# A change to a kernel

A Trainium2 kernel in Tile for eight cores. Each change is traced through the code before it is run; then its result is given, and at the end why.

## The inputs

From the reference program:

~~~python
D_MODEL = 1024
BATCH = 1
SEQ = 128
DEPTH = 1
DEC_BATCH = 1
DEC_SEQ = 512
PAST_LEN = 256
GRID_W = 64
POS_BASE = 10000.0
EPS = 1e-6
HG_HEADS = 4
HG_DK = 128
HG_DV = 128
HG_WIDTH = HG_HEADS * HG_DV
HG_CHUNK = 16
SG_GROUPS = 4
SG_WIDTH = 512
SG_GROUP_DIM = SG_WIDTH // SG_GROUPS
SG_CHUNK = 128
POOL_WINDOWS = (2, 4, 8, 16)
POOL_WIDTH = 512
POOL_GROUP_DIM = POOL_WIDTH // len(POOL_WINDOWS)
N_BRANCH = 3
IN_COLS = 5 * HG_WIDTH + 2 * SG_WIDTH + POOL_WIDTH + N_BRANCH * D_MODEL
D_FF = 2816
CONV_WIDTH = 3
N_MOD = 6
kernel_name = "hybrid_hgrn2_sgmlp_pool_diffusion_step"
_drawn_inputs = setup_float32
def setup_float32(seed: int = 0) -> dict:
    key = jax.random.key(0)
    ks = jax.random.split(key, 32)
    f32 = jnp.float32
    nrm = lambda k, shape, s: jax.random.normal(k, shape, f32) * s
    D = D_MODEL
    return {
        'x_prompt': nrm(ks[0], (BATCH, SEQ, D), 1.0),
        'x_sample': nrm(ks[1], (DEC_BATCH, DEC_SEQ, D), 1.0),
        'c': nrm(ks[2], (DEC_BATCH, D), 1.0),
        'state_hgrn': nrm(ks[3], (DEC_BATCH, DEPTH, 2, HG_HEADS, HG_DK, HG_DV), 0.5),
        'c_ctx': nrm(ks[4], (D,), 1.0),
        'norm_mix': 1.0 + nrm(ks[5], (DEPTH, D), 0.05),
        'norm_ffn': 1.0 + nrm(ks[6], (DEPTH, D), 0.05),
        'w_ada': nrm(ks[7], (DEPTH, D, N_MOD * D), 0.5 * D ** -0.5),
        'b_ada': nrm(ks[8], (DEPTH, N_MOD * D), 0.02),
        'w_in': nrm(ks[9], (DEPTH, D, IN_COLS), D ** -0.5),
        'lb_logits': nrm(ks[10], (DEPTH, 2, HG_WIDTH), 0.5),
        'hg_norm': 1.0 + nrm(ks[11], (DEPTH, HG_DV), 0.05),
        'w_branch_hg': nrm(ks[12], (DEPTH, HG_WIDTH, D), HG_WIDTH ** -0.5),
        'w_branch_sg': nrm(ks[13], (DEPTH, SG_WIDTH, D), SG_WIDTH ** -0.5),
        'w_branch_pool': nrm(ks[14], (DEPTH, POOL_WIDTH, D), POOL_WIDTH ** -0.5),
        'w_out': nrm(ks[15], (DEPTH, D, D), D ** -0.5),
        'sg_norm': 1.0 + nrm(ks[16], (DEPTH, SG_WIDTH), 0.05),
        'sg_w': nrm(ks[17], (DEPTH, SG_GROUPS, SG_CHUNK, SG_CHUNK), SG_CHUNK ** -0.5),
        'sg_b': 1.0 + nrm(ks[18], (DEPTH, SG_GROUPS, SG_CHUNK), 0.1),
        'pool_w': nrm(ks[19], (DEPTH, len(POOL_WINDOWS), POOL_GROUP_DIM, POOL_GROUP_DIM), POOL_GROUP_DIM ** -0.5),
        'pool_scale': 1.0 + nrm(ks[20], (DEPTH, POOL_WIDTH), 0.1),
        'ffn_up': nrm(ks[21], (DEPTH, D, 2 * D_FF), D ** -0.5),
        'ffn_conv_w': nrm(ks[22], (DEPTH, CONV_WIDTH, 2 * D_FF), CONV_WIDTH ** -0.5),
        'ffn_conv_b': nrm(ks[23], (DEPTH, 2 * D_FF), 0.02),
        'ffn_down': nrm(ks[24], (DEPTH, D_FF, D), D_FF ** -0.5),
        'final_norm': 1.0 + nrm(ks[25], (D,), 0.05),
    }
def setup_float32(seed=0):
    import zlib
    import numpy as np
    out = dict(_drawn_inputs(seed))
    spreads = {}
    factors = {'state_hgrn': 25.202,
     'norm_ffn': 4.078,
     'hg_norm': 8.0,
     'sg_norm': 8.0,
     'sg_b': 5.271,
     'pool_scale': 4.014,
     'ffn_conv_b': 8.0}
    for name, (base, spread) in spreads.items():
        noise = np.random.default_rng([zlib.crc32(name.encode()), seed]).standard_normal(out[name].shape)
        drawn = base * np.exp(spread * noise) if base else spread * noise
        out[name] = __import__('jax').numpy.asarray(drawn.astype(out[name].dtype))
    for name, factor in factors.items():
        out[name] = (out[name] * factor).astype(out[name].dtype)
    return out
def setup_inputs():
    return {k: jnp.asarray(v).astype(jnp.bfloat16) for k, v in setup_float32(0).items()}
~~~

## The kernel

This version passes the check below. Parts that the changes do not touch are left out, as marked.

~~~python
import numpy as np
import ml_dtypes
import concourse.bass as bass
from concourse import mybir
F32 = mybir.dt.float32
BF = mybir.dt.bfloat16
U16 = mybir.dt.uint16
AF = mybir.ActivationFunctionType
ALU = mybir.AluOpType
G8 = [list(range(8))]
D = 1024
EPS = 1e-6
NLEV = 7
def input_shard_spec():
    return {}
def _consts():
    bf = ml_dtypes.bfloat16
    t = np.arange(128)
    s_, t_ = np.meshgrid(t, t, indexing="ij")
    T = np.zeros((NLEV + 2, 128, 128), np.float32)
    M = np.zeros((6, 128, 32), np.uint16)
    for lv in range(NLEV):
        B = 128 >> lv
        m = (t_ // B) * B + B // 2 - 1
        right = (t_ % B) >= B // 2
        T[lv] = np.where(right, (s_ > m) & (s_ <= t_), (s_ > t_) & (s_ <= m))
    T[NLEV] = s_ <= t_
    T[NLEV + 1] = s_ > t_
    u, v = np.meshgrid(np.arange(32), np.arange(32), indexing="ij")
    for n, B in enumerate((32, 16, 8, 4, 2)):
        M[n] = np.tile((u // B == v // B) & (u % B < B // 2) & (v % B >= B // 2), (4, 1))
    M[5] = np.tile(u == v, (4, 1))
# ... lines 33 to 43 left out
        def full(n):
            a = np.zeros((n, n), np.float32)
            for q in range(n):
                lo, hi = max(q - w // 2, 0), min(q + w // 2, n)
                a[lo:hi, q] = 1.0 / (hi - lo)
                a[q, q] -= 1.0
            return a
# ... lines 51 to 59 left out
        per.append(np.concatenate(cols, axis=1))
    return np.stack(per).astype(np.uint16), pos
def kernel(tc, ins, outs):
# ... lines 63 to 67 left out
    sp = nc.sync.partition_id()
    vp = nc.vector.partition_id()
    V, A, P, T = nc.vector, nc.scalar, nc.gpsimd, nc.tensor
    NT, NM = (NLEV + 2) * 128, 6 * 32
    SET6 = "natural_log_exp_and_others"
    def dep(a, b, sync=False):
        tc.add_manual_dep(a.ins, b.ins.name, mybir.DependencyInfo(
            mybir.DependencyClass.Sync if sync else mybir.DependencyClass.NoSync, mybir.DependencyReason.DATA),
            reason="order")
    last = {}
    def load(out, in_, after=None, eng=None):
        eng = eng or nc.sync
        i = eng.dma_start(out=out, in_=in_)
        if id(eng) in last:
            dep(i, last[id(eng)])
        last[id(eng)] = i
        if after is not None:
            dep(i, after, True)
        return i
    import contextlib
    st = contextlib.ExitStack()
    with st:
        cp = st.enter_context(tc.sbuf_pool(name="const", bufs=1))
        wp = st.enter_context(tc.sbuf_pool(name="wts", bufs=1))
        wk = st.enter_context(tc.sbuf_pool(name="work", bufs=1))
# ... lines 93 to 96 left out
        xo = p0.tile([80, D], BF, name="xo")
        pos_t = p0.tile([80, D], BF, name="pos_t")
        rowsA = cp.tile([16, 128], BF, name="rowsA")
        idt = cp.tile([128, 128], BF, name="idt")
# ... lines 101 to 107 left out
        pre6 = A.preload_act_table_set(SET6)
        dep(pre6, last[id(nc.scalar)])
        wada_v = ins["w_ada"][0].rearrange("(k p) c -> p k c", p=128)
        wadaA = wp.tile([128, 8, 256], BF, name="wadaA")
        load(wadaA[:], wada_v[:, :, bass.ds(sp * 256, 256)])
        badaA = cp.tile([1, 256], BF, name="badaA")
        load(badaA[:], ins["b_ada"][:, bass.ds(sp * 256, 256)])
        rows = cp.tile([64, 128], BF, name="rows")
        RO = {}
# ... lines 117 to 123 left out
        NR = r0
        win = ins["w_in"][0].rearrange("(k p) c -> p k c", p=128)
        wf = wp.tile([128, 8, 128], BF, name="wf")
        wq = wp.tile([128, 8, 128], BF, name="wq")
        wi = wp.tile([128, 8, 320], BF, name="wi")
        wg = wp.tile([128, 8, 512], BF, name="wg")
# ... lines 130 to 132 left out
        CA = cp.tile([128, NT + NM + 128 + 768], U16, name="CA")
# ... lines 134 to 139 left out
        ones = cp.tile([128, 128], BF, name="ones")
        V.memset(ones[:], 1.0)
        eps = cp.tile([128, 1], F32, name="eps")
        V.memset(eps[:], EPS)
        def gather(src, dst, pat="R p f -> S p R f"):
            with tc.collective(replica_groups=G8, shared_outs=[dst], sems=1) as cc:
                inc = cc.remote_dma_broadcast_einops(dst, src, remote_sem=cc.sems[0], repeat=pat)
                cc.wait_inc(cc.sems[0], inc, acquire=[dst])
        def a2a(src, dst, pat="R p S f -> S p R f"):
            with tc.collective(replica_groups=G8, shared_outs=[dst], sems=1) as cc:
                inc = cc.remote_dma_broadcast_einops(dst, src, remote_sem=cc.sems[0], rearrange=pat)
                cc.wait_inc(cc.sems[0], inc, acquire=[dst])
        def bc(ap, n):
            return ap.unsqueeze(2).to_broadcast([ap.shape[0], ap.shape[1], n])
        vec = cp.tile([128, 64], F32, name="vec")
        hT_own = None
        xT = wk.tile([128, 8, 80], F32, name="xT")
        hT = wk.tile([128, 8, 640], BF, name="hT", tag="hT")
        cw = cp.tile([128, 6, 4], F32, name="cw")
        wsT = cp.tile([128, 128], BF, name="wsT")
        bcol = cp.tile([128, 1], F32, name="bcol")
        modA = wk.tile([128, 2, 8, 2], F32, name="modA")
        modB = wk.tile([128, 4, 8, 2], F32, name="modB")
        sc = wk.tile([128, 8, 2], BF, name="sc")
        A1 = wk.tile([128, 8, 2], F32, name="A1")
        xf = wk.tile([80, D], BF, name="xf")
        xgr = [p0.tile([128, 8, 328 - 8 * h], BF, name=f"xg{h}") for h in range(2)]
        xgs = [t[:, :, 0:320].rearrange("p r (k t) -> p r k t", k=4) for t in xgr]
        xhTs = [wk.tile([128, 328 - 8 * h], BF, name=f"xhT{h}") for h in range(2)]
        with tc.psum_pool(name="ps0", bufs=1) as ps0:
            pr = ps0.tile([128, 16], BF, name="pr")
            T.transpose(pr[:], rowsA[:], idt[:16, :16])
            vc = wk.tile([128, 16], F32, name="vc")
            ivc = V.tensor_copy(vc[:], pr[:])
            ec = wk.tile([128, 16], F32, name="ec")
# ... lines 175 to 183 left out
            sq = p0.tile([80, D], BF, name="sq")
            ss = wk.tile([80, 1], F32, name="ss")
# ... lines 186 to 189 left out
            xh = p0.tile([80, D], BF, name="xh")
            pm = ps0.tile([128, 2, 2], F32, name="pm")
# ... lines 192 to 198 left out
            for h in range(2):
                V.tensor_scalar(xh[:, h * 512:h * 512 + 512], xf[:, h * 512:h * 512 + 512], ss[:], None, op0=ALU.mult)
                px = ps0.tile([128, 4, 80], BF, name=f"px{h}")
# ... lines 202 to 205 left out
            pv = ps0.tile([128, 64], BF, name="pv")
            i_ = T.transpose(pv[:, :NR], rows[:NR, :], idt[:NR, :NR])
            dep(i_, ipx)
            wt0 = ps0.tile([128, 512], F32, name="wt0")
# ... lines 210 to 229 left out
            s0 = cp.tile([128, 128], BF, name="s0")
# ... lines 231 to 236 left out
            wadaB = wp.tile([128, 8, 512], BF, name="wadaB")
            sgw = cp.tile([128, 128], BF, name="sgw")
            load(sgw[:], ins["sg_w"][0][bass.ds(hs, 1), :, :].rearrange("a t s -> t (a s)"))
            rows2 = cp.tile([1, 128], BF, name="rows2")
            load(rows2[:], ins["sg_b"][0][bass.ds(hs, 1), :])
            vgain = cp.tile([128, 64], BF, name="vgain")
            load(vgain[:], ins["sg_norm"][0][bass.ds(sp * 64, 64)].partition_broadcast(128))
            crows = cp.tile([4, 704], BF, name="crows")
# ... lines 245 to 250 left out
        p2 = s2.enter_context(tc.sbuf_pool(name="p2", bufs=1, reuse_waits="tile"))
        o_snd = wk.tile([128, 8, 80], BF, name="o_snd")
        o_rcv = wk.tile([128, 8, 80], BF, name="o_rcv")
        sg_snd = wk.tile([64, 8, 80], BF, name="sg_snd")
        sg_rcv = wk.tile([64, 8, 80], BF, name="sg_rcv")
        pz_snd = wk.tile([128, 8, 2, 80], BF, name="pz_snd")
        pz_rcv = wk.tile([128, 8, 2, 80], BF, name="pz_rcv")
        P.memset(pz_snd[64:128, :, 1, :], 0.0)
        g_snd = wk.tile([128, 3, 8, 80], BF, name="g_snd")
        thg = wk.tile([128, 3, 8, 80], BF, name="thg")
        hgate = wk.tile([128, 4, 80], F32, name="hgate")
        merged = wk.tile([128, 8, 80], BF, name="merged")
        A2 = wk.tile([128, 8, 2], F32, name="A2")
        wsg = wb.tile([64, 8, D], BF, name="wsg")
        wpl = wb.tile([64, 8, 128], BF, name="wpl")
        wbp = wb.tile([128, 4, D], BF, name="wbp")
        wbh = wb.tile([128, 4, D], BF, name="wbh")
        wo = wb.tile([128, 8, D], BF, name="wo")
        wu = wp.tile([128, 8, 2, 352], BF, name="wu")
        wd = wp.tile([128, 3, D], BF, name="wd")
        with tc.psum_pool(name="psX", bufs=1) as psX, tc.psum_pool(name="psB", bufs=2) as psB:
            zf = psX.tile([128, 5, 128], F32, name="zf", tag="x")
            zqs = psB.tile([128, 512], F32, name="zqs", tag="w")
            zqp = psB.tile([128, 128], F32, name="zqp", tag="w")
# ... lines 275 to 286 left out
            eq = p2.tile([128, 640], F32, name="eq")
# ... lines 288 to 290 left out
            e = p2.tile([128, 5, 128], F32, name="e")
# ... lines 292 to 295 left out
            L = p2.tile([128, 5, 128], F32, name="L")
            A.activation(L[:], e[:], AF.Ln, bias=1.0)
            Lb = p2.tile([128, 5, 128], BF, name="Lb")
            iLb = V.tensor_copy(Lb[:], L[:])
            f = p2.tile([128, 5, 128], F32, name="f")
            A.activation(f[:], L[:], AF.Exp, scale=-1.0)
            ktok = p2.tile([128, 5, 128], BF, name="ktok")
            V.tensor_tensor(ktok[:], e[:], f[:], op=ALU.mult)
            A.activation(eq[:], eq[:], AF.Exp, scale=-1.0)
            PM = p2.tile([128, 2, 640], BF, name="PM")
            q1 = vp % 2
            def slot(e_, lo, hi):
                return PM[:, bass.ds(e_, 1), lo:hi].rearrange("p a t -> p (a t)")
            for src, lo, hi in ((zqs, 0, 512), (zqp, 512, 640)):
                V.scalar_tensor_tensor(slot(1 - q1, lo, hi), src[:], float(128 ** -0.5), eq[:, lo:hi], op0=ALU.mult, op1=ALU.mult)
            pk = psB.tile([128, 5, 128], BF, name="pk", tag="w")
# ... lines 312 to 314 left out
            Eall = p2.tile([128, NLEV + 1, 640], BF, name="Eall")
            Ev = []
            for l0, l1 in ((0, 4), (4, 8)):
                Dp = psB.tile([128, 4, 128], F32, name="Dp", tag="d")
# ... lines 319 to 324 left out
            Wc = p2.tile([128, 5, 32], BF, name="Wc")
            V.memset(Wc[:], 0.0)
            def blocks(dst, g0, g1):
                for j in range(5):
                    for b in range(4):
                        c0 = j * 128 + b * 32
                        T.matmul(dst[b * 32:b * 32 + 32, j, :], lhsT=g0[:, c0:c0 + 32], rhs=g1[:, c0:c0 + 32], start=True, stop=True)
            X = psX.tile([128, 5, 128], F32, name="X", tag="x")
            for lv in range(NLEV):
                B = 128 >> lv
                Dp = psB.tile([128, 4, 128], F32, name="Dp", tag="d")
                for j in range(4):
                    T.matmul(Dp[:, j, :], lhsT=Lb[:, j, :], rhs=Tt[:, lv, :], start=True, stop=True)
                E = Eall[:, lv, :]
# ... lines 339 to 349 left out
                else:
                    W = psB.tile([128, 5, 32], F32, name="W", tag="w")
                    blocks(W, Gt, Gt)
                    V.copy_predicated(Wc[:], Mt[:, lv - 2, :].unsqueeze(1).to_broadcast([128, 5, 32]), W[:])
                if lv == 1:
                    Dp = psB.tile([128, 4, 128], F32, name="Dp", tag="d")
                    for j in range(4):
                        T.matmul(Dp[:, j, :], lhsT=Tt[:, NLEV + 1, :], rhs=Lb[:, j, :], start=True, stop=True)
                    kend = p2.tile([128, 5, 128], BF, name="kend")
                    A.activation(Eall[:, NLEV, 0:512], Dp[:].rearrange("p j t -> p (j t)"), AF.Exp, scale=-1.0)
                    V.tensor_tensor(kend[:].rearrange("p j t -> p (j t)"), Eall[:, NLEV, :], ktok[:].rearrange("p j t -> p (j t)"), op=ALU.mult)
                    pdc = psB.tile([128, 5, 2], F32, name="pdc", tag="w")
                    for j in range(5):
                        T.matmul(pdc[:, j, :], lhsT=Lb[:, j, :], rhs=ones[:, 0:2], start=True, stop=True)
                    dec = p2.tile([128, 10], F32, name="dec")
                    A.activation(dec[:], pdc[:].rearrange("p j s -> p (j s)"), AF.Exp, scale=-1.0)
                if lv == 4:
                    Dp = psB.tile([128, 4, 128], F32, name="Dp", tag="d")
                    for j in range(4):
                        T.matmul(Dp[:, j, :], lhsT=Lb[:, j, :], rhs=Tt[:, NLEV, :], start=True, stop=True)
                    qpre = p2.tile([128, 4, 128], BF, name="qpre")
                    A.activation(qpre[:], Dp[:], AF.Exp, scale=-1.0)
                    V.tensor_tensor(qpre[:].rearrange("p j t -> p (j t)"), qpre[:].rearrange("p j t -> p (j t)"), slot(1 - q1, 0, 512), op=ALU.mult)
                if lv == 2:
                    W = psB.tile([128, 5, 32], F32, name="W", tag="w")
                    blocks(W, PM[:, 0, :], PM[:, 1, :])
                    V.copy_predicated(Wc[:], Mt[:, 5, :].unsqueeze(1).to_broadcast([128, 5, 32]), W[:])
                    Ssb = p2.tile([128, 5, 128], BF, name="Ssb")
# ... lines 378 to 380 left out
            itok = p2.tile([128, 5, 128], BF, name="itok")
            ztok = p2.tile([128, 5, 192], BF, name="ztok")
            for j0, j1 in ((0, 4), (4, 5)):
                zi = psB.tile([128, 4, 128], F32, name="zi", tag="f")
# ... lines 385 to 388 left out
            for j0, j1 in ((0, 2), (2, 4), (4, 5)):
                zi = psB.tile([128, 2, 192], F32, name="zu", tag="f")
# ... lines 391 to 394 left out
            U = psB.tile([128, 4, 128], F32, name="U", tag="d")
            for j in range(4):
                T.matmul(U[:, j, :], lhsT=kend[:, j, :], rhs=itok[:, j, :], start=True, stop=True)
            Up = psB.tile([128, 128], F32, name="Up", tag="w")
            iU = T.matmul(Up[:], lhsT=kend[:, 4, :], rhs=itok[:, 4, :], start=True, stop=True)
            Sall = p2.tile([128, 4, 128], F32, name="Sall")
            tp = [q1 * 3, q1 + 1, 2 - q1, q1 * (-3) + 3]
            def dsl(t, e_):
                return t[:, bass.ds(e_, 1), :].rearrange("p a v -> p (a v)")
# ... lines 404 to 408 left out
            Sb = p2.tile([128, 4, 128], BF, name="Sb")
            V.tensor_copy(Sb[:], Sall[:])
            oT = psX.tile([128, 5, 128], F32, name="oT", tag="x")
# ... lines 412 to 416 left out
            sfin = wk.tile([128, 128], BF, name="sfin")
            V.tensor_copy(sfin[:], Up[:])
            uv = p2.tile([128, 5, 128], BF, name="uv")
# ... lines 420 to 423 left out
            vsq = p2.tile([128, 5, 64], F32, name="vsq")
            V.tensor_tensor(vsq[:], uv[:, :, 64:128], uv[:, :, 64:128], op=ALU.mult)
            vss = p2.tile([128, 5], F32, name="vss")
            V.tensor_reduce(vss[:], vsq[:], axis=mybir.AxisListType.X, op=ALU.add)
            vssa = p2.tile([128, 8, 5], F32, name="vssa")
            gather(vss[:], vssa[:])
            a2a(o_snd[:], o_rcv[:])
            pws = psB.tile([128, 128], BF, name="pws", tag="w")
            T.transpose(pws[:], sgw[:], idt[:])
            V.tensor_copy(wsT[:], pws[:])
            pb = psB.tile([128, 2], F32, name="pb", tag="w")
            T.matmul(pb[:], lhsT=rows2[:], rhs=ones[0:1, 0:2], start=True, stop=True)
            V.tensor_copy(bcol[:], pb[:, 0:1])
            ppl = psX.tile([64, 5, 128], F32, name="ppl", tag="x")
# ... lines 438 to 445 left out
            V.tensor_copy(pz_snd[0:64, :, 1, :].rearrange("p r (j i) -> p j r i", j=5), ppl[:].rearrange("p j (r i) -> p j r i", r=8))
            px2 = psB.tile([128, 8, 80], BF, name="px2", tag="w")
# ... lines 448 to 452 left out
            sp_o, mins = {}, []
            def gate_matmul(m):
                pe_, dv_, ac_ = {3: (None, None, None), 2: (None, "vr", "vre"), 0: ("psg", "sg", "vre"), 1: (None, "sg", "vre")}[m]
                zs = psB.tile([128, 512], F32, name="zs", tag="d")
                zp = psB.tile([128, 128], F32, name="zp", tag="f")
                for k in range(8):
                    lw = wg[:, k, m * 128:(m + 1) * 128]
                    T.matmul(zs[:], lhsT=lw, rhs=hT[:, k, 0:512], start=k == 0, stop=k == 7)
                    i_ = T.matmul(zp[:], lhsT=lw, rhs=hT[:, k, 512:640], start=k == 0, stop=k == 7)
                    if pe_ and k == 7:
                        dep(i_, sp_o[pe_])
                tg = p2.tile([128, 640], F32, name="tg", bufs=2)
                i_ = A.activation(tg[:, 0:512], zs[:], AF.Exp, scale=-1.0)
                dep(i_, pre6)
                if ac_:
                    dep(i_, sp_o[ac_])
                i_ = A.activation(tg[:, 512:640], zp[:], AF.Exp, scale=-1.0)
                dep(i_, pre6)
                tgs.append(i_)
                i_ = V.tensor_scalar(tg[:], tg[:], float(2.0 ** 60), None, op0=ALU.min)
                mins.append(i_)
                if dv_:
                    dep(i_, sp_o[dv_])
                A.activation(tg[:], tg[:], AF.Ln, bias=1.0)
                return zs, zp, tg
            def spread(t):
                return (t[:, 0:512].rearrange("p (j r i) -> p j r i", j=4, r=8), t[:, 512:640].rearrange("p (r i) -> p r i", r=8))
            tgs = []
            zs, zp, tg = gate_matmul(3)
            A.activation(tg[:], tg[:], AF.Exp, scale=-1.0)
            tv, tpv = spread(tg)
            V.tensor_tensor(pz_snd[:, :, 0, 0:64].rearrange("p r (j i) -> p j r i", j=4), tv,
                            zs[:].rearrange("p (j r i) -> p j r i", j=4, r=8), op=ALU.mult)
            ipz = V.tensor_tensor(pz_snd[:, :, 0, 64:80], tpv, zp[:].rearrange("p (r i) -> p r i", r=8), op=ALU.mult)
            a2a(pz_snd[:].rearrange("p r m t -> p r (m t)"), pz_rcv[:].rearrange("p r m t -> p r (m t)"))
            def spatial():
                vr = p2.tile([128, 5], F32, name="vr")
                sp_o["vr"] = V.tensor_reduce(vr[:], vssa[:].rearrange("p r j -> p j r"), axis=mybir.AxisListType.X, op=ALU.add)
                i0 = A.activation(vr[:], vr[:], AF.Ln, scale=1.0 / 512, bias=eps[:])
                dep(i0, pre6)
                sp_o["vre"] = A.activation(vr[:], vr[:], AF.Exp, scale=-0.5)
                vn = p2.tile([128, 5, 64], BF, name="vn")
                for j in range(5):
                    V.scalar_tensor_tensor(vn[:, j, :], uv[:, j, 64:128], vr[:, j:j + 1], vgain[:], op0=ALU.mult, op1=ALU.mult)
                pmx = psB.tile([128, 320], F32, name="pmx", tag="w")
                T.matmul(pmx[:], lhsT=wsT[:], rhs=vn[:].rearrange("p j c -> p (j c)"), start=True, stop=True)
                osg = p2.tile([128, 5, 64], BF, name="osg")
                V.scalar_tensor_tensor(osg[:], pmx[:].rearrange("p (j c) -> p j c", j=5), bcol[:], uv[:, :, 0:64], op0=ALU.add, op1=ALU.mult)
                psg = psB.tile([64, 5, 128], BF, name="psg", tag="w")
                for j in range(5):
                    sp_o["psg"] = T.transpose(psg[:, j, :], osg[:, j, :], idt[:])
                sp_o["sg"] = V.tensor_copy(sg_snd[:].rearrange("p r (j i) -> p j r i", j=5), psg[:].rearrange("p j (r i) -> p j r i", r=8))
                a2a(sg_snd[:], sg_rcv[:])
            spatial()
            for m in (2, 0, 1):
                zs, zp, tg = gate_matmul(m)
                tv, tpv = spread(tg)
                A.activation(g_snd[:, m, :, 0:64].rearrange("p r (j i) -> p j r i", j=4), tv, AF.Exp, scale=-1.0)
                A.activation(g_snd[:, m, :, 64:80], tpv, AF.Exp, scale=-1.0)
                a2a(g_snd[:, m], thg[:, m])
            hh = wk.tile([128, 1], F32, name="hh")
            V.tensor_copy(hh[:], vec[:, RO["hgn"]:RO["hgn"] + 1])
            V.tensor_scalar(hgate[:], pz_rcv[:].rearrange("p (h e) m t -> p h e m t", e=2)[:, :, 0, 0, :], hh[:], None, op0=ALU.mult)
            load(wpl[:], ins["pool_w"][0].rearrange("g (a c) d -> c (g a) d", c=64), after=Ev[0])
            wov = ins["w_out"][0].rearrange("(r c) d -> c r d", c=128)
            wbpv = ins["w_branch_pool"][0].rearrange("(r c) d -> c r d", c=128)
            wbhv = ins["w_branch_hg"][0].rearrange("(r c) d -> c r d", c=128)
            wsgv = ins["w_branch_sg"][0].rearrange("(r c) d -> c r d", c=64)
            load(wbp[:], wbpv, after=Ev[0])
            load(wbh[:], wbhv, after=Ev[2])
            load(wsg[:, 0:4, :], wsgv[:, 0:4, :], after=Ev[4])
            load(wsg[:, 4:8, :], wsgv[:, 4:8, :], after=Ev[6])
            badaB = cp.tile([1, 512], BF, name="badaB")
            load(badaB[:], ins["b_ada"][:, bass.ds(sp * 512 + 2048, 512)])
            for q in range(2):
                load(wadaB[:, q * 4:q * 4 + 4, :], wada_v[:, q * 4:q * 4 + 4, bass.ds(sp * 512 + 2048, 512)], after=(ipz, mins[1])[q])
            for q in range(2):
                load(wo[:, q * 2:q * 2 + 2, :], wov[:, q * 2:q * 2 + 2, :], after=(sp_o["sg"], mins[3])[q])
        s2.close()
        s3 = contextlib.ExitStack()
        p3 = s3.enter_context(tc.sbuf_pool(name="p3", bufs=1, reuse_waits="tile"))
        CH = ((0, 48), (48, 80))
        x1c = [wk.tile([128, 8, hi - lo], F32, name=f"x1{n}") for n, (lo, hi) in enumerate(((0, 49), (48, 80)))]
        h2c = [wk.tile([128, 8, hi - lo], BF, name=f"h2o{n}") for n, (lo, hi) in enumerate(((0, 49), (48, 80)))]
        h2g = [wk.tile([128, 8, 8, hi - lo], BF, name=f"h2g{n}") for n, (lo, hi) in enumerate(((0, 49), (48, 80)))]
        with tc.psum_pool(name="psC", bufs=2) as psC:
            pp1 = psC.tile([128, 4, 80], F32, name="pp1", tag="s")
            for g in range(4):
                for a in range(2):
                    T.matmul(pp1[:, g, :], lhsT=wpl[:, 2 * g + a, :], rhs=pz_rcv[0:64, 2 * g + a, 1, :], start=a == 0, stop=a == 1)
            pool_o = p3.tile([128, 4, 80], BF, name="pool_o")
            i_ = V.tensor_tensor(pool_o[:], pp1[:], bc(vec[:, RO["psc"]:RO["psc"] + 4], 80), op=ALU.mult)
            macc = p3.tile([128, 2, 320], BF, name="macc")
            def branch(gi, kt, lhs, rhs):
                pb_ = psC.tile([128, 2, 512], F32, name="pb_", tag="big", bufs=3)
                for b in range(2):
                    for m in range(4):
                        for k in range(kt):
                            M_ = b * 4 + m
                            T.matmul(pb_[:, b, m * 80:(m + 1) * 80], lhsT=lhs(k, M_), rhs=rhs(k), start=k == 0, stop=k == kt - 1)
                th = thg[:, gi].rearrange("p (b m) t -> p b (m t)", b=2)
                return pb_[:, :, 0:320], th
            pbp, th = branch(2, 4, lambda k, m: wbp[:, k, m * 128:(m + 1) * 128], lambda k: pool_o[:, k, :])
            paces = [V.tensor_tensor(macc[:], th, pbp, op=ALU.mult)]
            osum = p3.tile([128, 4, 80], F32, name="osum")
            ov = o_rcv[:].rearrange("p (h e) t -> p h e t", e=2)
            V.tensor_tensor(osum[:], ov[:, :, 0, :], ov[:, :, 1, :], op=ALU.add)
            osq = p3.tile([128, 320], BF, name="osq")
            A.activation(osq[:], osum[:].rearrange("p h t -> p (h t)"), AF.Square)
            pss = psC.tile([128, 320], F32, name="pss", tag="s")
            T.matmul(pss[:], lhsT=ones[:], rhs=osq[:], start=True, stop=True)
            ors = p3.tile([128, 320], F32, name="ors")
            A.activation(ors[:], pss[:], AF.Ln, scale=1.0 / 128, bias=eps[:])
            A.activation(ors[:], ors[:], AF.Exp, scale=-0.5)
            V.tensor_tensor(osum[:], osum[:], hgate[:], op=ALU.mult)
            on = p3.tile([128, 4, 80], BF, name="on")
            i_ = V.tensor_tensor(on[:].rearrange("p h t -> p (h t)"), osum[:].rearrange("p h t -> p (h t)"), ors[:], op=ALU.mult)
            for q in (2, 3):
                load(wo[:, q * 2:q * 2 + 2, :], wov[:, q * 2:q * 2 + 2, :], after=i_)
            pbh, th = branch(0, 4, lambda k, m: wbh[:, k, m * 128:(m + 1) * 128], lambda k: on[:, k, :])
            mt = p3.tile([128, 2, 320], BF, name="mt")
            paces.append(V.tensor_tensor(mt[:], th, pbh, op=ALU.mult))
            V.tensor_tensor(macc[:], macc[:], mt[:], op=ALU.add)
            pbs, th = branch(1, 8, lambda k, m: wsg[:, k, m * 128:(m + 1) * 128], lambda k: sg_rcv[:, k, :])
            V.tensor_tensor(mt[:], th, pbs, op=ALU.mult)
            V.tensor_tensor(merged[:].rearrange("p (b m) t -> p b (m t)", b=2), macc[:], mt[:], op=ALU.add)
            wuv = ins["ffn_up"][0].rearrange("(k p) (a c) -> p k a c", p=128, a=2)
            for q in range(2):
                for a in range(2):
                    load(wu[:, q * 4:q * 4 + 4, a, :], wuv[:, q * 4:q * 4 + 4, a, bass.ds(sp * 352, 352)], after=paces[q])
            pmB = psC.tile([128, 4, 2], F32, name="pmB", tag="s")
            for m in range(4):
                for k in range(8):
                    T.matmul(pmB[:, m, :], lhsT=wadaB[:, k, m * 128:m * 128 + 128], rhs=sc[:, k, :], start=k == 0, stop=False)
                T.matmul(pmB[:, m, :], lhsT=badaB[:, m * 128:m * 128 + 128], rhs=ones[0:1, 0:2], start=False, stop=True)
            modB_own = wk.tile([128, 8], F32, name="modB_own")
# ... lines 589 to 591 left out
            pc = psC.tile([128, 6, 4], BF, name="pc", tag="s")
            for a in range(2):
                for m in range(3):
                    w = 128 if m < 2 else 96
                    T.transpose(pc[:w, a * 3 + m, :], crows[:, a * 352 + m * 128:a * 352 + m * 128 + w], idt[:4, :4])
# ... lines 597 to 599 left out
            po = [psC.tile([128, 4, 80], F32, name=f"po{b}", tag="s") for b in range(2)]
# ... lines 601 to 604 left out
            for n, (lo, hi) in enumerate(((0, 49), (48, 80))):
                x1, h2o, w = x1c[n], h2c[n], hi - lo
                parts = [(lo, min(hi, 64), 1)] + ([(64, hi, 0)] if hi > 64 else [])
                sq_ = p3.tile([128, 8, w], BF, name=f"sqa{n}")
                xn = p3.tile([128, 8, w], F32, name=f"xn{n}")
# ... lines 610 to 618 left out
                p_ = psC.tile([128, w], F32, name=f"pa{n}", tag="s")
                for k in range(8):
                    laststat = T.matmul(p_[:], lhsT=ones[:], rhs=sq_[:, k, :], start=k == 0, stop=k == 7)
                r_ = p3.tile([128, w], F32, name=f"ra{n}")
                A.activation(r_[:], p_[:], AF.Ln, scale=1.0 / D, bias=eps[:])
# ... lines 624 to 628 left out
        sall = wk.tile([128, 8, 128], BF, name="sall")
# ... lines 630 to 633 left out
        UW = (385, 258)
        h2n = [lt.tile([128, 8, UW[n]], BF, name=f"h2n{n}") for n in range(2)]
# ... lines 636 to 649 left out
        acts = [[lt.tile([128, (384, 257)[n]], BF, name=f"act{n}{m}") for m in range(3)] for n in range(2)]
        y_snd = [lt.tile([128, 8, 8, hi - lo], BF, name=f"ysnd{n}") for n, (lo, hi) in enumerate(CH)]
        y_rcv = [lt.tile([128, 8, 8, hi - lo], BF, name=f"yrcv{n}") for n, (lo, hi) in enumerate(CH)]
        fos = [lt.tile([hi - lo, D], BF, name=f"fo{n}") for n, (lo, hi) in enumerate(CH)]
        falls = [lt.tile([hi - lo, 8, D], BF, name=f"fall{n}") for n, (lo, hi) in enumerate(CH)]
        with tc.psum_pool(name="psD", bufs=2) as psD, tc.psum_pool(name="psE", bufs=1) as psE:
            def up(n):
                for m in range(3):
                    w = 128 if m < 2 else 96
                    cvs = []
                    for a in range(2):
                        U = psD.tile([128, UW[n]], F32, name="U", tag=f"u{a}")
# ... lines 662 to 672 left out
                        L_ = (384, 257)[n]
                        ci = a * 3 + m
                        cv = lt.tile([128, L_], F32, name=f"cv{a}{n}", bufs=2)
                        cb = lt.tile([128, L_], BF if a else F32, name=f"cb{a}{n}", bufs=2)
# ... lines 677 to 685 left out
                    sl = lt.tile([128, (384, 257)[n]], BF, name=f"sl{n}", bufs=2)
# ... lines 687 to 689 left out
            def down(n, m0, m1):
                for M_ in range(m0, m1):
                    y = psD.tile([128, 384], F32, name="y", tag="y" if n == 0 else ("y", "u0", "u1")[M_ % 3], **({"bufs": 3} if n == 0 or M_ % 3 == 0 else {}))
# ... lines 693 to 711 left out
            def total(n):
                lo, hi = CH[n]
                w = hi - lo
                y2 = psE.tile([128, 8, w], F32, name=f"y2{n}", tag="y2")
                for r in range(8):
                    pe_last[n] = T.matmul(y2[:].rearrange("p m t -> p (m t)"), lhsT=idt[:], rhs=y_rcv[n][:, r].rearrange("p m t -> p (m t)"),
                             start=r == 0, stop=r == 7)
                return y2
            def final(n, y2):
                lo, hi = CH[n]
                w = hi - lo
                x2 = lt.tile([128, 8, w], F32, name=f"x2{n}")
                V.tensor_tensor(x2[:], y2[:], x1c[n][:, :, 0:w], op=ALU.add)
                xb2 = lt.tile([128, 8, w], BF, name=f"xb2{n}")
                V.tensor_tensor(xb2[:], x2[:], bc(vec[:, RO["fin"]:RO["fin"] + 8], w), op=ALU.mult)
                sq_ = lt.tile([128, 8, w], BF, name=f"sqf{n}")
                A.activation(sq_[:], x2[:], AF.Square)
                p_ = psD.tile([w, 1], F32, name=f"pq{n}", tag="y", bufs=3)
                for k in range(8):
                    ipq = T.matmul(p_[:], lhsT=sq_[:, k, :], rhs=ones[:, 0:1], start=k == 0, stop=k == 7)
                pf = psE.tile([w, D], BF, name=f"pf{n}", tag="y2")
# ... lines 733 to 735 left out
                r3 = lt.tile([w, 1], F32, name=f"r3{n}")
# ... lines 737 to 749 left out
            wtile = psE.tile([128, 512], F32, name="wtile", tag="y2")
# ... lines 751 to 770 left out
~~~

## The check

Each version is built for the chip and then run in the instruction-level simulator with its race detector on. The run must end, and the outputs must be finite and agree with the reference within bounds. A version can fail by a data race, a semaphore race, a deadlock, NaN or inf, wrong values, a read of memory that it has not written, or a refusal by the build. The simulator fills memory that was never written with NaN and refuses most reads of bytes that still belong to an earlier tile. Tile gives a tile its slot at its first write; tiles of one tag take their slots in the order in which the code first writes them, while other ready work may be reordered; a deadlock over slots is found when the kernel is built.

## Change 1, to the kernel above

~~~diff
--- before.py
+++ after.py
@@ -253,9 +253,9 @@
         o_rcv = wk.tile([128, 8, 80], BF, name="o_rcv")
         sg_snd = wk.tile([64, 8, 80], BF, name="sg_snd")
         sg_rcv = wk.tile([64, 8, 80], BF, name="sg_rcv")
-        pz_snd = wk.tile([128, 8, 2, 80], BF, name="pz_snd")
-        pz_rcv = wk.tile([128, 8, 2, 80], BF, name="pz_rcv")
-        P.memset(pz_snd[64:128, :, 1, :], 0.0)
+        pz_snd = wk.tile([128, 8, 128], BF, name="pz_snd")
+        pz_rcv = wk.tile([128, 8, 128], BF, name="pz_rcv")
+        P.memset(pz_snd[64:128, :, 48:128], 0.0)
         g_snd = wk.tile([128, 3, 8, 80], BF, name="g_snd")
         thg = wk.tile([128, 3, 8, 80], BF, name="thg")
         hgate = wk.tile([128, 4, 80], F32, name="hgate")
@@ -378,6 +378,15 @@
                     V.tensor_tensor(Ssb[:], X[:], causal.unsqueeze(1).to_broadcast([128, 5, 128]), op=ALU.mult)
             for b in range(4):
                 V.tensor_copy(Ssb[b * 32:b * 32 + 32, :, b * 32:b * 32 + 32], Wc[b * 32:b * 32 + 32, :, :])
+            load(wpl[:], ins["pool_w"][0].rearrange("g (a c) d -> c (g a) d", c=64), after=Ev[0])
+            wov = ins["w_out"][0].rearrange("(r c) d -> c r d", c=128)
+            wbpv = ins["w_branch_pool"][0].rearrange("(r c) d -> c r d", c=128)
+            wbhv = ins["w_branch_hg"][0].rearrange("(r c) d -> c r d", c=128)
+            wsgv = ins["w_branch_sg"][0].rearrange("(r c) d -> c r d", c=64)
+            load(wbp[:], wbpv, after=Ev[0])
+            load(wbh[:], wbhv, after=Ev[2])
+            load(wsg[:, 0:4, :], wsgv[:, 0:4, :], after=Ev[4])
+            load(wsg[:, 4:8, :], wsgv[:, 4:8, :], after=Ev[6])
             itok = p2.tile([128, 5, 128], BF, name="itok")
             ztok = p2.tile([128, 5, 192], BF, name="ztok")
             for j0, j1 in ((0, 4), (4, 5)):
@@ -443,48 +452,36 @@
                     terms.append((j + 1, 4))
                 for n_, (sj, bi) in enumerate(terms):
                     T.matmul(ppl[:, j, :], lhsT=ztok[:, sj, 128:192], rhs=bandt[:, bi, :], start=n_ == 0, stop=n_ == len(terms) - 1)
-            V.tensor_copy(pz_snd[0:64, :, 1, :].rearrange("p r (j i) -> p j r i", j=5), ppl[:].rearrange("p j (r i) -> p j r i", r=8))
+            V.tensor_copy(pz_snd[0:64, :, 48:128].rearrange("p r (j i) -> p j r i", j=5), ppl[:].rearrange("p j (r i) -> p j r i", r=8))
             px2 = psB.tile([128, 8, 80], BF, name="px2", tag="w")
             for k in range(8):
                 i_ = T.transpose(px2[:, k, :], xf[:, k * 128:(k + 1) * 128], idt[:80, :80])
                 dep(i_, iU)
             i_ = A.activation(xT[:], px2[:], AF.Copy)
             dep(i_, pre6)
-            sp_o, mins = {}, []
-            def gate_matmul(m):
-                pe_, dv_, ac_ = {3: (None, None, None), 2: (None, "vr", "vre"), 0: ("psg", "sg", "vre"), 1: (None, "sg", "vre")}[m]
-                zs = psB.tile([128, 512], F32, name="zs", tag="d")
-                zp = psB.tile([128, 128], F32, name="zp", tag="f")
-                for k in range(8):
-                    lw = wg[:, k, m * 128:(m + 1) * 128]
-                    T.matmul(zs[:], lhsT=lw, rhs=hT[:, k, 0:512], start=k == 0, stop=k == 7)
-                    i_ = T.matmul(zp[:], lhsT=lw, rhs=hT[:, k, 512:640], start=k == 0, stop=k == 7)
-                    if pe_ and k == 7:
-                        dep(i_, sp_o[pe_])
-                tg = p2.tile([128, 640], F32, name="tg", bufs=2)
-                i_ = A.activation(tg[:, 0:512], zs[:], AF.Exp, scale=-1.0)
-                dep(i_, pre6)
-                if ac_:
-                    dep(i_, sp_o[ac_])
-                i_ = A.activation(tg[:, 512:640], zp[:], AF.Exp, scale=-1.0)
-                dep(i_, pre6)
-                tgs.append(i_)
-                i_ = V.tensor_scalar(tg[:], tg[:], float(2.0 ** 60), None, op0=ALU.min)
-                mins.append(i_)
-                if dv_:
-                    dep(i_, sp_o[dv_])
-                A.activation(tg[:], tg[:], AF.Ln, bias=1.0)
-                return zs, zp, tg
-            def spread(t):
-                return (t[:, 0:512].rearrange("p (j r i) -> p j r i", j=4, r=8), t[:, 512:640].rearrange("p (r i) -> p r i", r=8))
-            tgs = []
-            zs, zp, tg = gate_matmul(3)
+            sp_o = {}
+            tp_ = T.partition_id()
+            off = (tp_ % 2) * 256
+            zs = psB.tile([128, 256], F32, name="zgs", tag="d")
+            zp = psB.tile([128, 128], F32, name="zgp", tag="f")
+            for k in range(8):
+                lw = wg[:, k, 384:512]
+                T.matmul(zs[:], lhsT=lw, rhs=hT[:, k, bass.ds(off, 256)], start=k == 0, stop=k == 7)
+                T.matmul(zp[:], lhsT=lw, rhs=hT[:, k, 512:640], start=k == 0, stop=k == 7)
+            tg = p2.tile([128, 384], F32, name="tg")
+            i_ = A.activation(tg[:, 0:256], zs[:], AF.Exp, scale=-1.0)
+            dep(i_, pre6)
+            izg = A.activation(tg[:, 256:384], zp[:], AF.Exp, scale=-1.0)
+            dep(izg, pre6)
+            V.tensor_scalar(tg[:], tg[:], float(2.0 ** 60), None, op0=ALU.min)
+            A.activation(tg[:], tg[:], AF.Ln, bias=1.0)
             A.activation(tg[:], tg[:], AF.Exp, scale=-1.0)
-            tv, tpv = spread(tg)
-            V.tensor_tensor(pz_snd[:, :, 0, 0:64].rearrange("p r (j i) -> p j r i", j=4), tv,
-                            zs[:].rearrange("p (j r i) -> p j r i", j=4, r=8), op=ALU.mult)
-            ipz = V.tensor_tensor(pz_snd[:, :, 0, 64:80], tpv, zp[:].rearrange("p (r i) -> p r i", r=8), op=ALU.mult)
-            a2a(pz_snd[:].rearrange("p r m t -> p r (m t)"), pz_rcv[:].rearrange("p r m t -> p r (m t)"))
+            V.tensor_tensor(pz_snd[:, :, 0:32].rearrange("p r (j i) -> p j r i", j=2),
+                            tg[:, 0:256].rearrange("p (j r i) -> p j r i", j=2, r=8),
+                            zs[:].rearrange("p (j r i) -> p j r i", j=2, r=8), op=ALU.mult)
+            ipz = V.tensor_tensor(pz_snd[:, :, 32:48], tg[:, 256:384].rearrange("p (r i) -> p r i", r=8),
+                                  zp[:].rearrange("p (r i) -> p r i", r=8), op=ALU.mult)
+            a2a(pz_snd[:], pz_rcv[:])
             def spatial():
                 vr = p2.tile([128, 5], F32, name="vr")
                 sp_o["vr"] = V.tensor_reduce(vr[:], vssa[:].rearrange("p r j -> p j r"), axis=mybir.AxisListType.X, op=ALU.add)
@@ -504,30 +501,59 @@
                 sp_o["sg"] = V.tensor_copy(sg_snd[:].rearrange("p r (j i) -> p j r i", j=5), psg[:].rearrange("p j (r i) -> p j r i", r=8))
                 a2a(sg_snd[:], sg_rcv[:])
             spatial()
+            osum = wk.tile([128, 4, 80], F32, name="osum")
+            ov = o_rcv[:].rearrange("p (h e) t -> p h e t", e=2)
+            V.tensor_tensor(osum[:], ov[:, :, 0, :], ov[:, :, 1, :], op=ALU.add)
+            osq = p2.tile([128, 4, 80], BF, name="osq")
+            V.tensor_tensor(osq[:], osum[:], osum[:], op=ALU.mult)
+            pss = psB.tile([128, 320], F32, name="pss", tag="w")
+            ipss = T.matmul(pss[:], lhsT=ones[:], rhs=osq[:].rearrange("p h t -> p (h t)"), start=True, stop=True)
+            ors = p2.tile([128, 320], F32, name="ors")
+            i_ = A.activation(ors[:], pss[:], AF.Ln, scale=1.0 / 128, bias=eps[:])
+            dep(i_, pre6)
+            iors = A.activation(ors[:], ors[:], AF.Exp, scale=-0.5)
+            zr = pz_rcv[:].rearrange("p (h e) t -> p h e t", e=2)
+            hg_ = vec[:, RO["hgn"]:RO["hgn"] + 1]
+            for a, b, c_ in ((0, 32, zr[:, :, 0, 0:32]), (32, 64, zr[:, :, 1, 0:32]), (64, 80, zr[:, :, 0, 32:48])):
+                V.tensor_scalar(hgate[:, :, a:b], c_, hg_, None, op0=ALU.mult)
+            pp1 = psB.tile([128, 4, 80], F32, name="pp1", tag="w")
+            for g in range(4):
+                for a in range(2):
+                    ipp = T.matmul(pp1[:, g, :], lhsT=wpl[:, 2 * g + a, :], rhs=pz_rcv[0:64, 2 * g + a, 48:128], start=a == 0, stop=a == 1)
+            pool_o = wk.tile([128, 4, 80], BF, name="pool_o")
+            V.tensor_tensor(pool_o[:], pp1[:], bc(vec[:, RO["psc"]:RO["psc"] + 4], 80), op=ALU.mult)
+            V.tensor_tensor(osum[:], osum[:], hgate[:], op=ALU.mult)
+            on = wk.tile([128, 4, 80], BF, name="on")
+            ion = V.tensor_tensor(on[:].rearrange("p h t -> p (h t)"), osum[:].rearrange("p h t -> p (h t)"), ors[:], op=ALU.mult)
+            pre21 = A.preload_act_table_set("sigmoid_and_friends")
+            dep(pre21, sp_o["vre"])
+            dep(pre21, iors)
+            gsig = []
             for m in (2, 0, 1):
-                zs, zp, tg = gate_matmul(m)
-                tv, tpv = spread(tg)
-                A.activation(g_snd[:, m, :, 0:64].rearrange("p r (j i) -> p j r i", j=4), tv, AF.Exp, scale=-1.0)
-                A.activation(g_snd[:, m, :, 64:80], tpv, AF.Exp, scale=-1.0)
+                zs = psB.tile([128, 512], F32, name="zs", tag="d")
+                zp = psB.tile([128, 128], F32, name="zp", tag="f")
+                for k in range(8):
+                    lw = wg[:, k, m * 128:(m + 1) * 128]
+                    i_ = T.matmul(zs[:], lhsT=lw, rhs=hT[:, k, 0:512], start=k == 0, stop=k == 7)
+                    T.matmul(zp[:], lhsT=lw, rhs=hT[:, k, 512:640], start=k == 0, stop=k == 7)
+                    if m == 1 and k == 0:
+                        dep(i_, sp_o["psg"])
+                        dep(i_, ipss)
+                        dep(i_, ipp)
+                i_ = A.activation(g_snd[:, m, :, 0:64].rearrange("p r (j i) -> p j r i", j=4),
+                                  zs[:].rearrange("p (j r i) -> p j r i", j=4, r=8), AF.Sigmoid)
+                dep(i_, pre21)
+                i_ = A.activation(g_snd[:, m, :, 64:80], zp[:].rearrange("p (r i) -> p r i", r=8), AF.Sigmoid)
+                dep(i_, pre21)
+                gsig.append(i_)
                 a2a(g_snd[:, m], thg[:, m])
-            hh = wk.tile([128, 1], F32, name="hh")
-            V.tensor_copy(hh[:], vec[:, RO["hgn"]:RO["hgn"] + 1])
-            V.tensor_scalar(hgate[:], pz_rcv[:].rearrange("p (h e) m t -> p h e m t", e=2)[:, :, 0, 0, :], hh[:], None, op0=ALU.mult)
-            load(wpl[:], ins["pool_w"][0].rearrange("g (a c) d -> c (g a) d", c=64), after=Ev[0])
-            wov = ins["w_out"][0].rearrange("(r c) d -> c r d", c=128)
-            wbpv = ins["w_branch_pool"][0].rearrange("(r c) d -> c r d", c=128)
-            wbhv = ins["w_branch_hg"][0].rearrange("(r c) d -> c r d", c=128)
-            wsgv = ins["w_branch_sg"][0].rearrange("(r c) d -> c r d", c=64)
-            load(wbp[:], wbpv, after=Ev[0])
-            load(wbh[:], wbhv, after=Ev[2])
-            load(wsg[:, 0:4, :], wsgv[:, 0:4, :], after=Ev[4])
-            load(wsg[:, 4:8, :], wsgv[:, 4:8, :], after=Ev[6])
+            pre6 = A.preload_act_table_set(SET6)
+            dep(pre6, gsig[-1])
             badaB = cp.tile([1, 512], BF, name="badaB")
             load(badaB[:], ins["b_ada"][:, bass.ds(sp * 512 + 2048, 512)])
             for q in range(2):
-                load(wadaB[:, q * 4:q * 4 + 4, :], wada_v[:, q * 4:q * 4 + 4, bass.ds(sp * 512 + 2048, 512)], after=(ipz, mins[1])[q])
-            for q in range(2):
-                load(wo[:, q * 2:q * 2 + 2, :], wov[:, q * 2:q * 2 + 2, :], after=(sp_o["sg"], mins[3])[q])
+                load(wadaB[:, q * 4:q * 4 + 4, :], wada_v[:, q * 4:q * 4 + 4, bass.ds(sp * 512 + 2048, 512)], after=(ipz, ion)[q])
+            load(wo[:, :, 0:256], wov[:, :, 0:256], after=gsig[1])
         s2.close()
         s3 = contextlib.ExitStack()
         p3 = s3.enter_context(tc.sbuf_pool(name="p3", bufs=1, reuse_waits="tile"))
@@ -536,54 +562,38 @@
         h2c = [wk.tile([128, 8, hi - lo], BF, name=f"h2o{n}") for n, (lo, hi) in enumerate(((0, 49), (48, 80)))]
         h2g = [wk.tile([128, 8, 8, hi - lo], BF, name=f"h2g{n}") for n, (lo, hi) in enumerate(((0, 49), (48, 80)))]
         with tc.psum_pool(name="psC", bufs=2) as psC:
-            pp1 = psC.tile([128, 4, 80], F32, name="pp1", tag="s")
-            for g in range(4):
-                for a in range(2):
-                    T.matmul(pp1[:, g, :], lhsT=wpl[:, 2 * g + a, :], rhs=pz_rcv[0:64, 2 * g + a, 1, :], start=a == 0, stop=a == 1)
-            pool_o = p3.tile([128, 4, 80], BF, name="pool_o")
-            i_ = V.tensor_tensor(pool_o[:], pp1[:], bc(vec[:, RO["psc"]:RO["psc"] + 4], 80), op=ALU.mult)
             macc = p3.tile([128, 2, 320], BF, name="macc")
+            pe_b = [None]
             def branch(gi, kt, lhs, rhs):
                 pb_ = psC.tile([128, 2, 512], F32, name="pb_", tag="big", bufs=3)
                 for b in range(2):
                     for m in range(4):
                         for k in range(kt):
                             M_ = b * 4 + m
-                            T.matmul(pb_[:, b, m * 80:(m + 1) * 80], lhsT=lhs(k, M_), rhs=rhs(k), start=k == 0, stop=k == kt - 1)
+                            pe_b[0] = T.matmul(pb_[:, b, m * 80:(m + 1) * 80], lhsT=lhs(k, M_), rhs=rhs(k), start=k == 0, stop=k == kt - 1)
                 th = thg[:, gi].rearrange("p (b m) t -> p b (m t)", b=2)
                 return pb_[:, :, 0:320], th
             pbp, th = branch(2, 4, lambda k, m: wbp[:, k, m * 128:(m + 1) * 128], lambda k: pool_o[:, k, :])
             paces = [V.tensor_tensor(macc[:], th, pbp, op=ALU.mult)]
-            osum = p3.tile([128, 4, 80], F32, name="osum")
-            ov = o_rcv[:].rearrange("p (h e) t -> p h e t", e=2)
-            V.tensor_tensor(osum[:], ov[:, :, 0, :], ov[:, :, 1, :], op=ALU.add)
-            osq = p3.tile([128, 320], BF, name="osq")
-            A.activation(osq[:], osum[:].rearrange("p h t -> p (h t)"), AF.Square)
-            pss = psC.tile([128, 320], F32, name="pss", tag="s")
-            T.matmul(pss[:], lhsT=ones[:], rhs=osq[:], start=True, stop=True)
-            ors = p3.tile([128, 320], F32, name="ors")
-            A.activation(ors[:], pss[:], AF.Ln, scale=1.0 / 128, bias=eps[:])
-            A.activation(ors[:], ors[:], AF.Exp, scale=-0.5)
-            V.tensor_tensor(osum[:], osum[:], hgate[:], op=ALU.mult)
-            on = p3.tile([128, 4, 80], BF, name="on")
-            i_ = V.tensor_tensor(on[:].rearrange("p h t -> p (h t)"), osum[:].rearrange("p h t -> p (h t)"), ors[:], op=ALU.mult)
-            for q in (2, 3):
-                load(wo[:, q * 2:q * 2 + 2, :], wov[:, q * 2:q * 2 + 2, :], after=i_)
+            load(wo[:, :, 256:512], wov[:, :, 256:512], after=paces[0])
             pbh, th = branch(0, 4, lambda k, m: wbh[:, k, m * 128:(m + 1) * 128], lambda k: on[:, k, :])
             mt = p3.tile([128, 2, 320], BF, name="mt")
             paces.append(V.tensor_tensor(mt[:], th, pbh, op=ALU.mult))
+            for q in (2, 3):
+                load(wo[:, :, q * 256:q * 256 + 256], wov[:, :, q * 256:q * 256 + 256], after=paces[1])
             V.tensor_tensor(macc[:], macc[:], mt[:], op=ALU.add)
             pbs, th = branch(1, 8, lambda k, m: wsg[:, k, m * 128:(m + 1) * 128], lambda k: sg_rcv[:, k, :])
             V.tensor_tensor(mt[:], th, pbs, op=ALU.mult)
-            V.tensor_tensor(merged[:].rearrange("p (b m) t -> p b (m t)", b=2), macc[:], mt[:], op=ALU.add)
+            paces.append(V.tensor_tensor(merged[:].rearrange("p (b m) t -> p b (m t)", b=2), macc[:], mt[:], op=ALU.add))
             wuv = ins["ffn_up"][0].rearrange("(k p) (a c) -> p k a c", p=128, a=2)
             for q in range(2):
                 for a in range(2):
-                    load(wu[:, q * 4:q * 4 + 4, a, :], wuv[:, q * 4:q * 4 + 4, a, bass.ds(sp * 352, 352)], after=paces[q])
+                    load(wu[:, q * 4:q * 4 + 4, a, :], wuv[:, q * 4:q * 4 + 4, a, bass.ds(sp * 352, 352)], after=paces[2])
             pmB = psC.tile([128, 4, 2], F32, name="pmB", tag="s")
             for m in range(4):
                 for k in range(8):
-                    T.matmul(pmB[:, m, :], lhsT=wadaB[:, k, m * 128:m * 128 + 128], rhs=sc[:, k, :], start=k == 0, stop=False)
+                    i_ = T.matmul(pmB[:, m, :], lhsT=wadaB[:, k, m * 128:m * 128 + 128], rhs=sc[:, k, :], start=k == 0, stop=False)
+                    dep(i_, pe_b[0])
                 T.matmul(pmB[:, m, :], lhsT=badaB[:, m * 128:m * 128 + 128], rhs=ones[0:1, 0:2], start=False, stop=True)
             modB_own = wk.tile([128, 8], F32, name="modB_own")
             V.tensor_copy(modB_own[:], pmB[:].rearrange("p m s -> p (m s)"))
@@ -593,7 +603,8 @@
             for a in range(2):
                 for m in range(3):
                     w = 128 if m < 2 else 96
-                    T.transpose(pc[:w, a * 3 + m, :], crows[:, a * 352 + m * 128:a * 352 + m * 128 + w], idt[:4, :4])
+                    i_ = T.transpose(pc[:w, a * 3 + m, :], crows[:, a * 352 + m * 128:a * 352 + m * 128 + w], idt[:4, :4])
+                    dep(i_, pe_b[0])
             for a in range(2):
                 V.tensor_copy(cw[:, a * 3:a * 3 + 2, :], pc[:, a * 3:a * 3 + 2, :])
                 V.tensor_copy(cw[:96, a * 3 + 2, :], pc[:96, a * 3 + 2, :])
@@ -620,7 +631,8 @@
                 for k in range(8):
                     laststat = T.matmul(p_[:], lhsT=ones[:], rhs=sq_[:, k, :], start=k == 0, stop=k == 7)
                 r_ = p3.tile([128, w], F32, name=f"ra{n}")
-                A.activation(r_[:], p_[:], AF.Ln, scale=1.0 / D, bias=eps[:])
+                i_ = A.activation(r_[:], p_[:], AF.Ln, scale=1.0 / D, bias=eps[:])
+                dep(i_, pre6)
                 lastexp = A.activation(r_[:], r_[:], AF.Exp, scale=-0.5)
                 V.tensor_tensor(xn[:], xn[:], r_[:].unsqueeze(1).to_broadcast([128, 8, w]), op=ALU.mult)
                 for l_, h_, s in parts:
~~~

### Trace

1. The hunks, in order.
   - `pz_snd`/`pz_rcv` become `[128, 8, 128]` BF, and the Pool memset covers `[64:128, :, 48:128]`.
   - The `wpl`, `wbp`, `wbh` and `wsg` loads and four views move ahead of `itok`.
   - The pool copy targets columns 48:128.
   - Gate 3 is computed on 256 sample columns chosen by parity, plus 128 prompt columns (`zgs` tag d, `zgp` tag f).
   - `osum`, `osq`, `pss`, `ors`, `hgate`, `pp1`, `pool_o` and `on` move into the psB scope (tag w).
   - Gates 2, 0 and 1 use `AF.Sigmoid` between two table preloads.
   - The `wo` loads are re-cut, and the `wo` and `wu` loads are re-paced. The psC tags lose `pp1` and `pss`. New `dep` calls appear on PE and ACT.

2. Is every byte of `pz_snd` written before the exchange? Columns 0:32 come from the first `V.tensor_tensor` on all 128 partitions, and 32:48 from the second. Columns 48:128 come from `ppl` on partitions 0:64 and from the memset on 64:128. The union is 0:128 on every partition. `a2a(pz_snd[:], pz_rcv[:])` uses the three-dimensional form already used for `o_snd`, and follows all four writers in the code.

3. Do the shapes agree?
   - 256 splits as j=2, r=8, i=16 on the input side, and 32 as j=2, i=16 on the output side.
   - The prompt part is 128 = 8·16 into 16 columns.
   - The pool part is 80 = 5·16.
   - Each multiply has one PSUM input (`zs` or `zp`) and one SBUF input (`tg`). The PSUM page allows VectorE one tensor input from PSUM.

4. Does the parity split rebuild the right tokens? Token j·128+r·16+i goes to receiver r.
   - An even core has `off` = 0 and covers j=0,1. An odd core has `off` = 256 and covers j=2,3. The range ends at 512 within 640.
   - The receiver views slot 2h+e. It puts e=0, 0:32 into `hgate[:, :, 0:32]`, e=1, 0:32 into 32:64, and e=0, 32:48 into 64:80. For receiver 3, column 32 is j=2, i=0, token 304, which is the old column 2·16.
   - This needs both cores of a pair to hold the same `wg[:, :, 384:512]`. The load of `wg` is left out. Four heads of 128 columns over eight cores and the pair view `(h e)` fit that, but the load itself is unseen.

5. Is the dynamic PE operand sound? `tp_ = T.partition_id()` is taken on the engine that uses it, as `vp` is for VectorE. The range starts at element 0 or 256 of a BF row, which is aligned, and the partition dimension stays dim 0. `zs` and `zp` alternate across two tags, hence two banks. Each has its own `start=k == 0`, and since they lie in two banks neither clears the other's bits. The Trainium skill puts the clear at one 2 KiB bank.

6. PSUM space and slots in psX/psB. `x` is 2560 bytes, two banks; w, d and f have two banks each, eight in all. The new `pss` and `pp1` are 4·80·4 = 1280 bytes each, so they fit a w bank.
   - Order on w: `pws, pb, px2, pmx, psg, pss, pp1`. `pss` takes the slot of `pmx`, freed by the `osg` read. `pp1` takes the slot of `psg`, freed by the `sg_snd` copy, or that of `pss`, freed by the Ln.
   - Order on d: `U, zgs, zs(2), zs(0), zs(1)`. `zs(0)` needs `zgs`, freed by the `pz_snd` multiply. `zs(1)` needs `zs(2)`, freed by the Sigmoid of m=2.

7. Could those waits close a cycle? The Sigmoid of m=2 waits on `pre21`, which waits on `sp_o["vre"]` and `iors`. `iors` needs `ipss`, which needs `osq` from `o_rcv` and the freed `pmx`. None of these needs a d slot beyond `zgs` or anything from m=2, 0 or 1. The first matmul of m=1 waits on `psg`, `ipss` and `ipp`. `ipp` needs `pz_rcv` and `wpl`, and neither needs m=1. All edges point back in code order. Across cores, the exchanges keep their order: vss, o, pz, sg, then gates 2, 0, 1. The receipts of o and pz depend only on earlier sends.

8. Do the moved loads meet their data? `Ev[6]` is read after the `for lv in range(NLEV)` loop. The appends are among left-out lines, but the old index was the same, and the point now lies past all seven levels. The target tiles exist already, declared before psX. `wpl` is written before `pp1` in code, where formerly its reader was in psC, so the earlier reader follows the earlier load. The load chain follows code order, and its waits name earlier ACT work.

9. Activation tables. Could the gate-3 Exp or Ln run after `pre21`, there being no edge from them? The ScalarE page says the back end puts a load before every activation that needs one, so that would cost time, not values. Does `"sigmoid_and_friends"` exist? The skill lists `sigmoid_and_others`, and its table is not presented as exhaustive. The spelling cannot be settled from the printed lines; a refusal there stays possible. `pre6` is rebound after `gsig[-1]`, and the later Ln gets `dep(i_, pre6)`, a backward edge on ACT.

10. Values of the new gates. `AF.Sigmoid` reads fp32 PSUM and writes BF SBUF, the same quantity as exp(-ln(1+exp(-z))). The 2^60 clamp stays for gate 3, so no infinity reaches Ln there. `osq` by VectorE multiply equals the former Square. `ors`, and the order of `osum` times `hgate` times `ors`, are unchanged. `hg_` is an F32 [128,1] scalar from `vec`, the same values as the removed `hh`.

11. Lifetimes: are `on`, `pool_o`, `osum` or `hgate` read after `s2.close()`? `on` and `pool_o` are, in the branches, and both come from `wk`. `osq` and `ors` are in p2 and end before the close.

12. Space. `wk` gains 1280+640+640 = 2560 and loses 1024 plus `hh`, about +1532 bytes. p2 loses 5120-1536 = 3584 and gains 640+1280, net -1664. While p2 is open the total therefore falls. In the last stage `wk` alone grows by 1.5 KiB. The printed `wk`, `cp` and `wp` tiles come to about 110 KB there and the printed `lt` tiles to about 97 KB, against about 208 KiB. Left-out lines could hold more tiles, so a small risk remains.

13. psC: `big` is two banks times three, `s` two, eight in all. Order on s is now `pmB, pc, po0, po1, pa…`; only the two heads went, with their writers and readers. `pe_b[0]` is the last matmul of the third branch when `pmB` is coded, so `dep(i_, pe_b[0])` points back. `pb_` has three slots for three branches.

14. Loads in psC. `wo` gets columns 0:256, 256:512, 512:768 and 768:1024, the full 1024, all coded before the `po` lines. `paces[2]` is the `merged` write, appended before the `wu` loads that index it. Their chain waits on VectorE work that needs none of these loads.

15. Removed names: `mins`, `tgs`, `gate_matmul` and `hh` have no remaining use in the printed lines. A use in left-out lines cannot be judged.

16. Weighing. No race, cycle or unwritten byte follows from the printed code. The riskiest new access is `hgate` assembled from both parities of `pz_rcv`, closed by the `(0, 32, ...), (32, 64, ...), (64, 80, ...)` loop with `off = (tp_ % 2) * 256`. What remains is the table-set name, the final-stage space and the unseen `wg` load. The forecast is a pass, with a build refusal as the leading alternative.

Verdict before the run: it passes the check (chance of passing: 79 in 100).

### Result

The version passed the check.

## Why change 1 passed

A near version read memory that it had not written, or went out of bounds:

~~~text
concourse.bass_interp.WorkerFailure: Worker process crashed during simulation: 1 (exit code 1), 2 (exit code 1), 3 (exit code 1), 4 (exit code 1), 5 (exit code 1), 6 (exit code 1), 8 (exit code 1)
Worker 1 raised RuntimeError: Attempt to read data for sbuf tensor wpl_296 (id: 58) accessed memory that's uninitialized
(The other workers' errors are in this exception's `raised`, and on stderr.)
~~~

From that version to this one:

~~~diff
--- before.py
+++ after.py
@@ -379,4 +379,13 @@
             for b in range(4):
                 V.tensor_copy(Ssb[b * 32:b * 32 + 32, :, b * 32:b * 32 + 32], Wc[b * 32:b * 32 + 32, :, :])
+            load(wpl[:], ins["pool_w"][0].rearrange("g (a c) d -> c (g a) d", c=64), after=Ev[0])
+            wov = ins["w_out"][0].rearrange("(r c) d -> c r d", c=128)
+            wbpv = ins["w_branch_pool"][0].rearrange("(r c) d -> c r d", c=128)
+            wbhv = ins["w_branch_hg"][0].rearrange("(r c) d -> c r d", c=128)
+            wsgv = ins["w_branch_sg"][0].rearrange("(r c) d -> c r d", c=64)
+            load(wbp[:], wbpv, after=Ev[0])
+            load(wbh[:], wbhv, after=Ev[2])
+            load(wsg[:, 0:4, :], wsgv[:, 0:4, :], after=Ev[4])
+            load(wsg[:, 4:8, :], wsgv[:, 4:8, :], after=Ev[6])
             itok = p2.tile([128, 5, 128], BF, name="itok")
             ztok = p2.tile([128, 5, 192], BF, name="ztok")
@@ -541,13 +550,4 @@
             pre6 = A.preload_act_table_set(SET6)
             dep(pre6, gsig[-1])
-            load(wpl[:], ins["pool_w"][0].rearrange("g (a c) d -> c (g a) d", c=64), after=Ev[0])
-            wov = ins["w_out"][0].rearrange("(r c) d -> c r d", c=128)
-            wbpv = ins["w_branch_pool"][0].rearrange("(r c) d -> c r d", c=128)
-            wbhv = ins["w_branch_hg"][0].rearrange("(r c) d -> c r d", c=128)
-            wsgv = ins["w_branch_sg"][0].rearrange("(r c) d -> c r d", c=64)
-            load(wbp[:], wbpv, after=Ev[0])
-            load(wbh[:], wbhv, after=Ev[2])
-            load(wsg[:, 0:4, :], wsgv[:, 0:4, :], after=Ev[4])
-            load(wsg[:, 4:8, :], wsgv[:, 4:8, :], after=Ev[6])
             badaB = cp.tile([1, 512], BF, name="badaB")
             load(badaB[:], ins["b_ada"][:, bass.ds(sp * 512 + 2048, 512)])
~~~

The place most easily broken is the pool product, now inside the psB scope: `lhsT=wpl[:, 2 * g + a, :]`. In the base kernel that matmul stood in psC, after `load(wpl[:], ...)`. The change moves the reader ahead of the load's old place, so the load has to move too.

The near version left the loads after `dep(pre6, gsig[-1])`, below `pp1`. Its message, "sbuf tensor wpl_296 ... uninitialized", names the tile. The only printed reader of `wpl` is the `pp1` matmul, so that matmul is the failing read, although the message names no instruction. The two differing hunks do nothing but move these loads.

The rule comes from the code's order and Tile's dependency tracking: a read depends on accesses already traced. A load written later cannot feed it; it is only a write that must follow the read. A read traced first therefore finds no writer.

Here `load(wpl[:], ..., after=Ev[0])` stands before `itok`, hence before `pp1`, and the matmul waits for the DMA. `wbp`, `wbh` and `wsg` are read only in psC, so their place was safe in both versions. In the base kernel, `wpl` was protected because `pp1` stood in psC.

The pass settles nothing about the chip; neither version was run there.

The trace in hindsight. The forecast was right, by the right cause. Step 8 decided it: "`wpl` is written before `pp1` in code". Step 16 ranked `hgate` as the riskiest access instead; the near version failed at `wpl`.

Step 1 is false where it says that `hgate` moves into the psB scope: the base kernel already computed it there, and the change only moves it earlier and splits it in three; of the names listed, only `pss` and `pp1` carry tag w. Step 14 holds for the loads coded in psC, which wait on `paces`, but it leaves out one wait: the first `wo` load, columns 0:256, stands in the psB scope and has `after=gsig[1]`, an `A.activation`.

The space figures recount: wk +1532, p2 -1664 bytes.

The pass settles the build's acceptance of `"sigmoid_and_friends"`, the final-stage space, and that the unseen `wg` load suits the parity split. Steps 4 (`wg` load), 8 (where `Ev` is filled, and "earlier ACT work"), 12 (whether more tiles stand there) and 15 (unseen uses) rested on left-out lines.

To carry over. When a change moves a reader of a loaded weight earlier in Tile code, check that the load is also written before the new reader; a load coded after it gives that read nothing to wait for.
